# A change to a kernel

A Trainium2 kernel in raw Bass. Each change is traced through the code before it is run; then its result is given, and at the end why.

## The inputs

From the reference program:

~~~python
D_MODEL = 1024
BATCH = 1
SEQ = 256
DEPTH = 2
N_A_LAYERS = DEPTH // 2
N_B_LAYERS = DEPTH - N_A_LAYERS
HEAD_DIM = 64
RWKV_HEADS = D_MODEL // HEAD_DIM
DECAY_LORA = 64
AAA_LORA = 64
GATE_LORA = 160
ATTN_HEADS = D_MODEL // HEAD_DIM
KV_HEADS = 4
GROUP = ATTN_HEADS // KV_HEADS
WINDOW = 128
BLOCK = 128
D_FF = 2816
CONV_WIDTH = 3
RMS_EPS = 1e-6
GN_EPS = 64e-5
NEG_INF = -1e30
N_MIXERS = 2
CHUNK = 128
GMLP_WIDTH = 2 * D_MODEL
GMLP_GROUPS = 8
GMLP_GROUP_DIM = GMLP_WIDTH // GMLP_GROUPS
FOX_HEAD_DIM = 64
FOX_HEADS = D_MODEL // FOX_HEAD_DIM
FOX_WIDTH = FOX_HEADS * FOX_HEAD_DIM
Q_BLOCK = 128
D_FF_2 = 4 * D_MODEL
N_GMLP = (DEPTH + 1) // 2
N_FOX = DEPTH // 2
LN_EPS = 1e-5
_drawn_inputs = setup_inputs
def setup_inputs(seed=0):
    out = dict(first_inputs(seed))
    for name, value in second_inputs(seed + 1).items():
        if name != "x":
            out[name + "_2"] = value
    return out
def setup_inputs(seed=0):
    import zlib
    import numpy as np
    out = dict(_drawn_inputs(seed))
    spreads = {}
    factors = {'w_decay1': 8.0,
     'w_decay2': 8.0,
     'sinks': 5.565,
     'conv_b': 3.408,
     'gmlp_ln_g_2': 8.0,
     'gmlp_ln_b_2': 8.0,
     'fox_q_g_2': 30.947,
     'fox_k_g_2': 33.54,
     'mix_norm_g_2': 5.824,
     'mlp_norm_g_2': 3.805}
    for name, (base, spread) in spreads.items():
        noise = np.random.default_rng([zlib.crc32(name.encode()), seed]).standard_normal(out[name].shape)
        drawn = base * np.exp(spread * noise) if base else spread * noise
        out[name] = __import__('jax').numpy.asarray(drawn.astype(out[name].dtype))
    for name, factor in factors.items():
        out[name] = (out[name] * factor).astype(out[name].dtype)
    return out
~~~

## The kernel

This version passes the check below. Parts that the changes do not touch are left out, as marked.

~~~python
from contextlib import ExitStack
import concourse.bass as bass
from concourse import mybir
ACT = mybir.ActivationFunctionType
ALU = mybir.AluOpType
F32 = mybir.dt.float32
F32R = mybir.dt.float32r
AXX = mybir.AxisListType.X
P = 128
T = 256
NT = T // P
D = 1024
NF = D // P
H = 16
HD = 64
# ... lines 16 to 26 left out
S_R, S_K, S_A, S_W, S_H, S_X, S_MA, S_MB = 0, 2048, 4096, 6144, 8192, 10248, 12296, 14344
# ... lines 28 to 30 left out
AT_S, AT_PT, AT_ST = 12288, 13440, 14208
# ... lines 32 to 36 left out
    slots, at = [], {}
# ... lines 38 to 42 left out
        at[name] = len(slots)
# ... lines 44 to 84 left out
    phase("fo", [d(A["fox_w_out_2"][0], 256 * q) for q in range(4)])
    mlp(1)
    return slots, at
def core_stages():
    def order(text):
        return [(w[:-2], int(w[-2]), int(w[-1])) for w in text.split()]
    return order("""
        kn00 kn10 kn20 kn30 sb00 sb01
        ad00 ad01 bonus00 a200 a201 sk00 y100 a400 y101 a401 sk01 tok00 ya00 ya01 tok01
        rv00 xz00 rv01 xz01 l00 yk00 l01 yk01 lz00 lz01 z200 sb10 z201 sb11
        u00 u01 ad10 ad11 sv00 st00 sv01 st01 a210 sk10 a211 rs10 rs11 y110 a410 sk11 y111 a411
        u10 u11 y00 y01 ys10 ys11 tok10 ya10 tok11 ya11 sv10 st10 sv11 st11 rv10 xz10 rv11 xz11 y10 y11
        l10 yk10 l11 yk11 rs20 lz10 rs21 lz11 z210 ys20 z211 ys21
        sv20 u20 sv21 u21 st20 st21 y20 rs30 rs31 ys30 ys31 u30 u31 y21 y30 y31""")
def build(nc, A, out):
    slots, at = weight_stream(A)
    special = [n for n, s in enumerate(slots) if s[0] in ("L1A", "L1G", "L2", "G2", "KEPT")]
    def unit0(n):
        return 2 * (n - sum(s < n for s in special))
    unit_slot = [(n, j) for n in range(len(slots)) if n not in special for j in range(2)]
    stages = core_stages()
    stage_no = {s: k for k, s in enumerate(stages)}
    with ExitStack() as ctx:
        def sb(name, shape, dt=F32):
# ... lines 109 to 111 left out
        x_sb = sb("x_sb", [P, NT, D])
        xs = sb("xs", [P, NT, D])
        raw = sb("raw", [P, RAW, 2048])
        uhi = sb("uhi", [P, RING, 1024], F32R)
        ulo = sb("ulo", [P, RING, 1024], F32R)
        xn_hi = sb("xn_hi", [P, NF, T], F32R)
        xn_lo = sb("xn_lo", [P, NF, T], F32R)
        xm_hi = sb("xm_hi", [P, NF, T], F32R)
        xm_lo = sb("xm_lo", [P, NF, T], F32R)
        sc_ = sb("scratch", [P, SCRATCH])
        gb = sb("gb", [P, 3, D])
        vec = sb("vec", [P, 640])
        ident = sb("ident", [P, P])
        ones = sb("ones", [P, P])
        bones = sb("bones", [P, P])
        causal = sb("causal", [P, P])
        tm = sb("tm", [P, 6, HD])
        stat = sb("stat", [P, 48])
        epsc = sb("epsc", [P, 4])
        lh = sb("lh", [P, T])
        tg = sb("tg", [P, 2, T])
        sm = sb("sm", [P, 128])
        ps = ctx.enter_context(nc.psum_tensor("ps", [P, 4096], F32))
        def S(off, n=2048):
            return sc_[:, off:off + n]
        def bank(b, n=512, off=0):
            return ps[:, 512 * b + off:512 * b + off + n]
        def acc(tok, half=None, base=0):
            if half is None:
                return ps[:, 512 * base + 1024 * tok:512 * base + 1024 * tok + 1024]
            return bank(base + 2 * tok + half)
# ... lines 143 to 149 left out
        rep = xs[:, 0, 2 * T:2 * T + P]
# ... lines 151 to 157 left out
        fqs = stat[:, 40:41]
        YG = gb[:, 0:2, :]
# ... lines 160 to 162 left out
        def by_head(ap):
            return ap.rearrange("p (h i) -> p h i", i=HD)
        def by_pair(ap):
            return ap.rearrange("p (j u i) -> p j u i", u=2, i=HD)
# ... lines 167 to 170 left out
        def core_buf(g, name):
            r, c = core_at(g)
            return by_head(r[:, c + 512 * CORE_SLOT[name]:c + 512 * CORE_SLOT[name] + 512])
# ... lines 174 to 182 left out
        def ra_view(u, jt, c):
            v = sc_[64 * u:64 * u + 64, 0:16384].rearrange("p (a b) -> p a b", b=8192)
            return v[:, :, T * jt + c.start:T * jt + c.stop]
        def core_kept(n, g, name):
            if n:
                v = f3(S(S_K if name == "ArbT" else S_A))[:, 4 * g:4 * g + 4, 0:P]
                return v.rearrange("p j (u t) -> p j u t", t=HD)
# ... lines 190 to 196 stand in the diff
                   "ya": (("A4", "A4T"), ("A4I", "Y")), "xz": (("A8I", "Y"), ("Y", "A8I")),
                   "l": (("Xn", "AoT"), ("AoT", "Xn")), "lz": (("L", "LT"), ("LTI", "Z")), "z2": (("L2I", "Z1"),)}
# ... lines 199 to 205 stand in the diff
        for k, st in enumerate(stages):
            if st[0] == "st":
                n = stage_no[("sv", st[1], st[2])]
                ring_bank[k], ring_use[k] = ring_bank[n], ring_use[n]
                continue
            free = range(8)
            if k < stage_no[("bonus", 0, 0)] or k > stage_no[("yk", 1, 0)]:
                free = range(4, 8)
            elif k > stage_no[("yk", 0, 0)]:
                free = range(2, 8)
            ring_bank[k] = sorted(free, key=lambda b: ring_last[b])[0:CORE_BANKS.get(st[0], 2)]
            ring_use[k] = []
            for b in ring_bank[k]:
                ring_last[b] = k
                ring_total[b] += 1
                ring_use[k].append(ring_total[b])
        head_cols = xs[:, 0, 0:T].rearrange("p (f c) -> p f c", c=32)
        head_rows = xs[:, 1, :].rearrange("p (f c) -> p f c", c=P)
        k_squares = gb[:, 0:2, :].rearrange("p g (f t) -> p (g f) t", t=T)
        def swa_kz(g, u):
            return S(W_KZ).rearrange("p (g u t) -> p g u t", u=2, t=T)[:, g, u, :]
# ... lines 227 to 285 left out
        core_ps = sem("core_ps")
        moved = [sem(f"moved{b}") for b in range(8)]
# ... lines 288 to 370 left out
        def split_hi(act, m, i=None):
# ... lines 372 to 378 left out
            nc.scalar.activation(ring_unit(uhi, m, n), raw_unit(n, j), ACT.Copy).then_inc(hi_done, 1)
# ... lines 380 to 394 left out
        def mm(o, l, r, start, stop):
            return nc.tensor.matmul(o, l, r, start=start, stop=stop, skip_group_check=True)
# ... lines 397 to 451 left out
        def _(sp):
            for n in range(NT):
                sp.dma_start(x_sb[:, n, :], A["x"][0][P * n:P * n + P, :]).then_inc(x_in[n], 16)
            def load(n, i=None):
# ... lines 456 to 458 left out
                if n >= RAW:
# ... lines 460 to 467 left out
                    if at["v"] <= o < at["v"] + 4:
                        for g in range(2):
                            k = stage_no[("z2", 1, g)]
                            for b, use in zip(ring_bank[k], ring_use[k]):
                                sp.wait_ge(moved[b], use)
                        late = (None, ("u", 2, 0), ("st", 2, 0), ("rs", 3, 1))[o - at["v"]]
                        if late is not None:
                            sp.wait_ge(core_ps, stage_no[late] + 1)
# ... lines 476 to 535 left out
        def _(pool):
            steps = [0]
            def step(ins):
                steps[0] += 1
                ins.then_inc(pool_step, 1)
                pool.wait_ge(pool_step, steps[0])
# ... lines 542 to 605 left out
            def row(dst, src, s):
                n = src.shape[-1]
                pool.dma_start(dst, src.to_broadcast([P, n])).then_inc(s, 16)
# ... lines 609 to 627 left out
            pool.dma_start(S(AT_SINK, H), A["sinks"][0:1, :].to_broadcast([P, H])).then_inc(aux_in, 16)
# ... lines 629 to 634 left out
            pool.dma_start(S(G_LG, 2048), A["gmlp_ln_g_2"][0:1, :].to_broadcast([P, 2048])).then_inc(aux_in, 16)
            pool.dma_start(S(G_LB, 2048), A["gmlp_ln_b_2"][0:1, :].to_broadcast([P, 2048])).then_inc(aux_in, 16)
# ... lines 637 to 664 left out
        def _(pe):
# ... lines 666 to 764 left out
            for tok in range(NT):
                for half in range(2):
                    mm(acc(tok, half), tg0[:, P * tok:P * tok + P], g2[:, 512 * half:512 * half + 512], True, False)
# ... lines 768 to 771 left out
            for tok in range(NT):
                for half in range(2):
                    i = 2 * tok + half
                    last = mm(acc(tok, half), tg1[32 * i:32 * i + 32, P * tok:P * tok + P],
# ... lines 776 to 779 left out
            def wait_moved(stage):
                k = stage_no[stage]
                for b, use in zip(ring_bank[k], ring_use[k]):
                    pe.wait_ge(moved[b], use)
            rt, kt_, bt, at_ = (f3(S(q)) for q in (S_R, S_K, S_A, S_H))
            def core(name, i, g):
                k = stage_no[(name, i, g)]
                for b, use in zip(ring_bank[k], ring_use[k]):
                    if use > 1:
                        pe.wait_ge(moved[b], use - 1)
                    elif b < 4:
                        pe.wait_ge(v_done, 2)
                o = [bank(b) for b in ring_bank[k]]
                halves = [slice(0, 64), slice(64, 128)]
# ... lines 794 to 796 left out
                if name == "bonus":
                    pe.wait_ge(v_done, 2)
                    rk = f3(S(S_W))
                    for tok in range(NT):
                        for f in range(NF):
                            last = mm(o[0][:, 16 * tok + 2 * f:16 * tok + 2 * f + 2], rk[:, f, P * tok:P * tok + P], rks[:, f, :],
                                      True, True)
                elif name in ("sb", "sk"):
                    for j in range(4):
# ... lines 806 to 813 stand in the diff
                    adt = core_buf(g, "AdT")
                    for e in range(8):
                        for h in range(2):
                            hh = halves[h]
                            last = mm(o[0][hh, HD * e:HD * e + HD], adt[hh, e, :], ident[hh, hh], True, True)
                            if e % 2:
                                c = HD * (e // 2)
                                last = mm(o[1][halves[1 - h], c:c + HD], adt[hh, e, :], ident[hh, hh], True, True)
                elif name in CORE_MM:
                    if name == "a2":
                        pe.wait_ge(moved[ring_bank[stage_no[("ad", i, g)]][0]], ring_use[stage_no[("ad", i, g)]][0])
                    if name in CORE_TI:
                        pe.wait_ge(ti_done, ti_stages.index((CORE_TI[name], i, g)) + 1)
                    for j in range(4):
                        for n, (l, r) in enumerate(CORE_MM[name]):
                            for u in range(2):
                                for h in range(2):
                                    e = 2 * j + u
                                    if name == "l":
                                        oo = o[n][halves[h], HD * e:HD * e + HD]
                                    else:
                                        oo = o[u][halves[h ^ u], 256 * n + HD * j:256 * n + HD * j + HD]
                                    last = mm(oo, core_buf(g, l)[halves[h], e, :], core_buf(g, r)[halves[h], e, :], True,
                                              True)
                elif name in ("rv", "yk"):
                    pe.wait_ge(vc_done, i + 1)
                    if name == "yk":
                        for b in (2 * i, 2 * i + 1):
# ... lines 842 to 852 stand in the diff
                            last = nc.tensor.transpose(o[q][:, P * j:P * j + P],
                                                       (bt, kt_)[g][:, 4 * q + j, P * i:P * i + P], ident[:, :])
                else:
                    n, hh, c = i // 2, halves[i % 2], slice(64 * i, 64 * i + 64)
                    if name in ("rs", "ys"):
                        wait_moved(("st", i - 1, g))
                        if name == "rs":
                            wait_moved(("rv", n, g))
                        else:
# ... lines 862 to 877 stand in the diff
                        else:
                            for q in range(2):
                                wait_moved(("tok", n, q))
                        if name == "y":
                            wait_moved(("sb", n, g))
                            pe.wait_ge(core_ps, stage_no[("ys", i, 1) if i else ("yk", n, 1)] + 1)
                        for j in range(4 * g, 4 * g + 4):
# ... lines 885 to 900 stand in the diff
                    pe.wait_ge(mixlo_done, 2)
                    pe.wait_ge(gate_done, 2)
                if k == 1:
                    pe.wait_ge(proj_done, 16)
                    head_sums(k_squares, 4)
                if k == NF - 1:
                    pe.wait_ge(ops_done, 1)
                    core(*stages[4])
                    core(*stages[5])
                if k == 3:
                    pe.wait_ge(krecip_done, 1)
                    spread(k_norm, 4, core_ps)
            d_gemm(pe, "v", xn_hi, xn_lo, before=before_v)
            for st in stages[6:]:
                core(*st)
                if st == ("u", 3, 1):
# ... lines 917 to 919 left out
            for b in range(4, 8):
                pe.wait_ge(moved[b], ring_total[b])
            m = unit0(at["o"])
            for tok in range(NT):
                t = slice(P * tok, P * tok + P)
# ... lines 925 to 928 left out
                for j in range(5):
# ... lines 930 to 934 left out
                    for half in range(2):
                        c = slice(512 * half, 512 * half + 512)
                        mm(acc(tok, half, 4), xn_hi[:, j, t], wh[:, c], j == 0, False)
                        mm(acc(tok, half, 4), xn_hi[:, j, t], wl[:, c], False, False)
                    for half in range(2):
                        c = slice(512 * half, 512 * half + 512)
# ... lines 941 to 1191 left out
        def _(act):
# ... lines 1193 to 1198 left out
            def step(ins):
                steps[0] += 1
                ins.then_inc(act_step, 1)
                act.wait_ge(act_step, steps[0])
# ... lines 1203 to 1209 left out
            def rms(n, tok):
                A_(xs[:, tok, :], x_sb[:, tok, :], ACT.Square, accum_out=stat[:, tok:tok + 1]).then_inc(sq_done, 1)
# ... lines 1212 to 1214 left out
            def out_rms(k, tok, base):
                n = NT * (NT * k + tok)
                s0, s1, s2 = (stat[:, c + tok:c + tok + 1] for c in (8, 28, 30))
                A_(S(1024 * tok, 512), acc(tok, 0, base), ACT.Square, scale=D ** -0.5, accum_out=s0).then_inc(hsq_done, 1)
# ... lines 1219 to 1224 left out
                A_(stat[:, 10 + tok:11 + tok], s2, ACT.Sqrt, bias=s1).then_inc(hrms_done, 1)
# ... lines 1226 to 1240 left out
            def split_x(s, e, g, dst=xn_hi):
                for b in range(4):
# ... lines 1243 to 1245 left out
                    for f in range(2):
                        src = bank(b, T, T * f)
                        sc = 1.0 if g is None else col(g + 2 * b + f)
                        A_(dst[:, 2 * b + f, :], src, ACT.Copy, scale=sc).then_inc(xhi_done, 1)
# ... lines 1250 to 1284 left out
            for f in range(NF):
# ... lines 1286 to 1288 left out
                A_(xn_hi[:, f, :], f3(S(S_W))[:, f, :], ACT.Copy).then_inc(rhi_done, 1)
# ... lines 1290 to 1292 left out
            A_(lh[64:128, :], bank(7, T)[64:128, :], ACT.Copy).then_inc(lora_done, 1)
            def mixhi(k, src, dst):
                act.wait_ge(mix_done, k)
                A_(dst[:, :, :], f3(S(src)), ACT.Copy).then_inc(mixhi_done, 1)
# ... lines 1297 to 1309 left out
            A_(lh[:, :], bank(5, T), ACT.Copy).then_inc(gpart_done, 1)
# ... lines 1311 to 1322 left out
            def gates():
                act.wait_ge(lo_done, unit0(at["kept"] - RAW) + 2)
                for tok in range(NT):
                    act.wait_ge(gate_ps, tok + 1)
                    A_(gate_kept[:, tok, :], acc(tok), ACT.Copy).then_inc(gate_done, 1)
# ... lines 1328 to 1339 left out
            for tok in range(NT):
                A_(bonus_kept[:, tok, :], acc(tok), ACT.Copy).then_inc(v_done, 1)
            def gn_square(n):
                A_(S(S_MA, 1024), acc(n), ACT.Square).then_inc(ysq_done, 1)
            def gn_root(n):
                act.wait_ge(yvar_done, n + 1)
                A_(stat[:, 32:48], stat[:, 16:32], ACT.Sqrt, bias=epsc[:, 1:2], scale=1.0 / HD).then_inc(ystd_done, 1)
            def gated_hi(tok):
                for b in range(2):
                    act.wait_ge(tr_done, 4 + 2 * tok + b + 1)
                    A_(xn_hi[:, 4 * b:4 * b + 4, P * tok:P * tok + P],
                       bank(2 * tok + b).rearrange("p (f t) -> p f t", t=P), ACT.Copy).then_inc(xhi_done, 2)
            core_act = {"a2": ("A2", "A2T"), "a4": ("A4", "A4T"), "xz": ("Xn", "Z")}
            for k, (name, i, g) in enumerate(stages):
                if name not in (*core_act, "ad", "y1", "l", "z2", "rv", "tok", "u", "bonus"):
                    continue
                act.wait_ge(core_ps, k + 1)
                if name == "bonus":
                    A_(sm[:, 16:48], bank(ring_bank[k][0], 32), ACT.Copy).then_inc(bon_done, 1)
                    act.sem_inc(moved[ring_bank[k][0]], 1)
                    continue
                for q, b in enumerate(ring_bank[k]):
                    o = bank(b)
                    if name == "ad":
                        if q:
                            continue
                        ins = A_(core_buf(g, "Ad"), by_head(o), ACT.Copy)
                    elif name in core_act:
                        ins = A_(core_two(g, core_act[name], q), two(b), ACT.Copy)
                    elif name == "l":
                        ins = A_(core_buf(g, ("L", "LT")[q]), by_head(o), ACT.Copy)
                    elif name == "y1":
                        ins = A_(core_buf(g, "Y").rearrange("p (j u) t -> p j u t", u=2)[:, :, q, :],
                                 by_head(o[:, 0:256]), ACT.Copy)
# ... lines 1374 to 1385 stand in the diff
                if (name, i, g) == ("l", 1, 1):
                    gn_root(0)
                if (name, i, g) == ("u", 2, 1):
                    upto(28)
            gated_hi(0)
            act.wait_ge(core_ps, len(stages))
            gn_square(1)
# ... lines 1393 to 1398 left out
            def conv_ffn(l):
                m0, HP0 = unit0(at[f"ffn{l}"]), l * NP1
                caf = [S(C_A, 512).rearrange("p (f t) -> p f t", t=T), S(C_B, 512).rearrange("p (f t) -> p f t", t=T)]
                def taps(q, i=None):
# ... lines 1403 to 1405 left out
                    for part in range(2):
                        for t in range(2):
                            k = part * 22 + 2 * q + t
                            w = vec[:, bass.ds(V_CW + (3 * l + 2) * 44 + k + c, 1)]
                            last = A_(caf[part][:, t, :], bank(4 + 2 * (q % 2) + part, T, T * t), ACT.Copy, scale=w)
# ... lines 1411 to 1418 left out
                def hid_hi(q, i=None):
# ... lines 1420 to 1423 left out
                    A_(hid(xm_hi, ffn_buf(q)), S(C_H, 512).rearrange("p (f t) -> p f t", t=T), ACT.Copy)\
# ... lines 1425 to 1453 left out
            for tok in range(NT):
# ... lines 1455 to 1457 left out
                A_(S(W_V + 256 * tok, 256), bank(4 + tok, 256, 256), ACT.Copy).then_inc(v_done, 1)
                act.sem_inc(proj_done, 1)
                proj_q[0] += 1
            def swa_keys():
                for b in range(2):
                    act.wait_ge(kt_ps, b + 1)
                    kz = S(W_KZ).rearrange("p (g u t) -> p g u t", u=2, t=T)
                    A_(kz[0:64, 2 * b:2 * b + 2, 0, :], f3(bank(b))[0:64], ACT.Copy).then_inc(kz_done, 1)
            proj("q", f3(S(W_Q)), scale=SCALE, between=swa_keys)
            warm(ACT.Exp)
            def attention(a, name, fox):
                N0, m0 = 16 * a, unit0(at[name])
                st = S(AT_ST, 160).rearrange("p (h k) -> p h k", k=10)
                def half_hi(s):
                    for b in range(2):
                        act.wait_ge(att_ot, 4 * a + 2 * s + b + 1)
                        f = 4 * s + 2 * b
                        A_(xn_hi[:, f:f + 2, :], f3(bank(2 * s + b)), ACT.Copy).then_inc(att_ohi, 1)
                for h in range(H):
# ... lines 1477 to 1481 left out
                    A_(pt[:, 128:384], pt[:, 128:384], ACT.Exp, bias=st[:, h, 3:4],
                       accum_out=st[:, h, 5:6]).then_inc(att_exp, 1)
# ... lines 1484 to 1498 left out
            for h in range(2):
                upto(m + 8 * h + 11)
                act.wait_ge(unit_done, m + 8 * h + 8)
                for tok in range(NT):
                    A_(vg[:, tok, 1024 * h:1024 * h + 1024], acc(tok, base=4 - 4 * h), ACT.Gelu_apprx_tanh,
                       accum_out=stat[:, 16 + 2 * tok + h:17 + 2 * tok + h]).then_inc(gv_done, 1)
# ... lines 1505 to 1507 left out
            for tok in range(NT):
                A_(S((C_A, G_U + 2048)[tok], 2048), vg[:, tok, :], ACT.Square, bias=stat[:, 20 + tok:21 + tok],
                   accum_out=stat[:, 22 + tok:23 + tok]).then_inc(gsq_done, 1)
                upto(mu_ + 5 + tok)
            act.wait_ge(gsq_done, 2)
            A_(stat[:, 24:26], stat[:, 22:24], ACT.Sqrt, bias=epsc[:, 2:3], scale=1.0 / 2048).then_inc(gstd_done, 1)
# ... lines 1514 to 1518 left out
            def gate_hi(q):
# ... lines 1520 to 1522 left out
                A_(hid(xm_hi, q % 3), S(C_H, 512).rearrange("p (f t) -> p f t", t=T), ACT.Copy).then_inc(hhi_done, 1)
# ... lines 1524 to 1563 left out
            def head_squares(m, base):
                act.wait_ge(unit_done, m + 8)
                for tok in range(NT):
                    A_(S(F_V + D * tok, D), acc(tok, base=base), ACT.Square).then_inc(fsq_done, 1)
# ... lines 1568 to 1602 left out
            for tok in range(NT):
                A_(S(F_G + D * tok, D), acc(tok, base=4), ACT.Sigmoid).then_inc(fgate_done, 1)
# ... lines 1605 to 1608 left out
            A_(S(F_V, D), acc(0), ACT.Copy).then_inc(v_done, 1)
# ... lines 1610 to 1614 left out
        def _(dve):
# ... lines 1616 to 1621 left out
            def step(ins):
                steps[0] += 1
                ins.then_inc(dve_step, 1)
                dve.wait_ge(dve_step, steps[0])
                return ins
            TT, TS, STT = nc.vector.tensor_tensor, nc.vector.tensor_scalar, nc.vector.scalar_tensor_tensor
# ... lines 1628 to 1635 left out
            def norm(n, nxt_units=None):
                for tok in range(NT):
                    dve.wait_ge(rms_done, NT * n + tok + 1)
                    step(nc.vector.reciprocal(stat[:, 4 + tok:5 + tok], stat[:, 2 + tok:3 + tok]))
                    for c in ((slice(0, D),), (slice(0, D // 2), slice(D // 2, D)))[tok]:
                        TS(xs[:, tok, c], x_sb[:, tok, c], stat[:, 4 + tok:5 + tok], None, ALU.mult).then_inc(xs_done, 1)
# ... lines 1642 to 1652 left out
            def out_norm(n, nxt_units, k, row, loads, base=0):
                dve.wait_ge(gb_in[row], 16 * loads)
                for tok, (s, v) in enumerate(((tok_ps, n), (unit_done, nxt_units))):
                    dve.wait_ge(s, v)
                    TT(xs[:, tok, 512:1024], acc(tok, 1, base), gb[:, row, 512:1024], ALU.mult).then_inc(hg_half, 1)
# ... lines 1658 to 1694 left out
            def mixlo(k, src, hi, lo):
                dve.wait_ge(mixhi_done, k)
                TT(lo[:, :, :], f3(S(src)), hi[:, :, :].bitcast(F32), ALU.subtract).then_inc(mixlo_done, 1)
# ... lines 1698 to 1741 left out
            TT(S(S_MA).rearrange("p (k t) -> p k t", t=HD), G4,
               sm[:, 48:80].unsqueeze(2).to_broadcast([P, 4 * NF, HD]), ALU.subtract).then_inc(dd_done, 1)
# ... lines 1744 to 1772 left out
            dve.wait_ge(core_ps, 4)
            for q in range(4):
                kk = f3(S(S_H))[:, 2 * q:2 * q + 2, :]
                TT(kk, kk, f3(bank(4 + q)), ALU.mult).then_inc(moved[4 + q], 1)
            upto(22)
            for q in range(4):
                dve.wait_ge(moved[4 + q], 1)
# ... lines 1780 to 1787 left out
            def b16(ap):
                return ap.unsqueeze(2).to_broadcast([P, H, HD])
            def center(n):
# ... lines 1791 to 1793 left out
                mean = stat[:, 16 + 16 * n:32 + 16 * n]
                step(nc.vector.tensor_reduce(mean, h16(v), AXX, ALU.add))
                step(TS(mean, mean, 1.0 / HD, None, ALU.mult))
                TT(h16(xs[:, n, :]), h16(v), b16(mean), ALU.subtract).then_inc(vc_done, 1)
# ... lines 1798 to 1801 left out
            def bonus_add(n):
                dve.wait_ge(gb_in[2], 16)
                TT(bonus_kept[:, n, :], bonus_kept[:, n, :], gb[:, 2, :], ALU.add).then_inc(gnb_done, 1)
# ... lines 1805 to 1807 left out
                step(TT(bonus_kept[:, n, :], bonus_kept[:, n, :], gate_kept[:, n, :], ALU.mult))
            def gain_gate(n):
                dve.wait_ge(gb_in[2], 32)
                step(TT(gate_kept[:, n, :], gate_kept[:, n, :], gb[:, 2, :], ALU.mult))
            def gn_sums(n):
                dve.wait_ge(ysq_done, n + 1)
                nc.vector.tensor_reduce(stat[:, 16:32], h16(S(S_MA, 1024)), AXX, ALU.add).then_inc(yvar_done, 1)
# ... lines 1815 to 1824 stand in the diff
                for c in (slice(0, D),) if n == 0 else (slice(0, D // 2), slice(D // 2, D)):
                    TT(YG[:, n, c], YG[:, n, c], bonus_kept[:, n, c], ALU.add).then_inc(y_done, 1)
            def gated_lo(tok):
                for b in range(2):
                    dve.wait_ge(xhi_done, 4 * tok + 2 * b + 2)
                    c = slice(P * tok, P * tok + P)
                    TT(xn_lo[:, 4 * b:4 * b + 4, c], bank(2 * tok + b).rearrange("p (f t) -> p f t", t=P),
                       xn_hi[:, 4 * b:4 * b + 4, c].bitcast(F32), ALU.subtract).then_inc(xlo_done, 2)
            def beside(stage):
# ... lines 1834 to 1836 left out
                elif stage == ("sb", 1, 1):
                    bonus_times(0)
                    bonus_times(1)
                elif name == "sk" and i == 1:
                    bonus_add(g)
                elif name == "ya" and i == 1:
                    bonus_gate(g)
                elif name == "st" and i == 1:
                    gain_gate(g)
                elif stage == ("rs", 2, 1):
                    gn_sums(0)
                elif stage == ("lz", 1, 1):
                    gn_scale(0)
                    gn_gain(0)
                elif stage == ("st", 2, 1):
                    gn_bonus(0)
                    upto(25)
                elif stage == ("rs", 3, 1):
                    upto(27)
            def heads8(mask):
                return tm[:, mask:mask + 1, :].to_broadcast([P, 4, HD])
            def half_heads(ap, u):
                return ap.rearrange("p (j u) t -> p j u t", u=2)[:, :, u, :]
            def eye(heads):
                return tm[:, 4:5, :].to_broadcast([P, heads, HD])
            for k, (name, i, g) in enumerate(stages):
                if name not in ("sb", "sk", "ad", "a2", "a4", "ya", "l", "lz", "rs", "st"):
                    continue
                o = [bank(b) for b in ring_bank[k]]
                if name == "ad":
                    dve.wait_ge(moved[ring_bank[k][0]], ring_use[k][0])
                    TT(half_heads(core_buf(g, "Y"), 0), half_heads(core_buf(g, "Ad"), 0), eye(4), ALU.add)
                    TT(half_heads(core_buf(g, "Y"), 1), by_head(o[1][:, 0:256]), eye(4), ALU.add)\
                        .then_inc(moved[ring_bank[k][1]], 1)
                    continue
                if name in ("a2", "a4", "l"):
                    for b, use in zip(ring_bank[k], ring_use[k]):
                        dve.wait_ge(moved[b], use)
                    dst, a = {"a2": ("A2I", "A2T"), "a4": ("A4I", "A4T"), "l": ("LTI", "LT")}[name]
                    TT(core_buf(g, dst), core_buf(g, a), eye(8), ALU.add).then_inc(ti_done, 1)
                    continue
                dve.wait_ge(core_ps, k + 1)
                if name in ("ya", "lz"):
                    names = {"ya": ("A8I", "Y"), "lz": ("L2I", "Z1")}[name]
                    for u in range(2):
                        TT(core_two(g, names, u), two(ring_bank[k][u]),
                           tm[:, 4:6, :].unsqueeze(2).to_broadcast([P, 2, 4, HD]), ALU.add)\
                            .then_inc(moved[ring_bank[k][u]], 1)
                    beside((name, i, g))
                    continue
                if name in ("sb", "sk"):
                    v = [o[u].rearrange("p (j k t) -> p j k t", k=2, t=HD) for u in range(2)]
                    if name == "sb":
# ... lines 1890 to 1892 left out
                    for u in range(2):
                        if name == "sk":
                            dst = core_keys()[:, g].rearrange("p (j u) k t -> p j u k t", u=2)[:, :, u]
                            ins = TT(dst, v[u], tm[:, 0:2, :].unsqueeze(1).to_broadcast([P, 4, 2, HD]), ALU.mult)
                        else:
                            TT(half_heads(core_buf(g, "AoT"), u), v[u][:, :, 1, :], heads8(3), ALU.mult)
                            ins = TT(core_kept(i, g, "ArbT")[:, :, u, :], v[u][:, :, 0, :], heads8(0), ALU.mult)
                        ins.then_inc(moved[ring_bank[k][u]], 1)
# ... lines 1901 to 1911 stand in the diff
                if name == "st":
                    js = slice(4 * g, 4 * g + 4)
                    scale = eS[:, js, i:i + 1].to_broadcast([P, 4, HD])
                    if i == 0:
                        ins = TT(S0[:, js], o8[:, js], scale, ALU.mult)
                    else:
                        step(TT(S0[:, js], o8[:, js], S0[:, js], ALU.add))
                        ins = TT(S0[:, js], S0[:, js], scale, ALU.mult)
                ins.then_inc(moved[ring_bank[k][0]], 1)
# ... lines 1921 to 1933 left out
            def conv_ffn(l):
                m0, HP0 = unit0(at[f"ffn{l}"]), l * NP1
                c_ = [S(C_A, 512).rearrange("p (f t) -> p f t", t=T), S(C_B, 512).rearrange("p (f t) -> p f t", t=T)]
                def taps(q, i=None):
                    k, c = (0, 0) if i is None else (2 * i, 4 * i)
                    for back in (1, 2):
                        for part in range(2):
                            dve.wait_ge(tap_mid if back == 1 else tap_one,
                                        2 * k + 2 * (HP0 + q) + 1 + part)
                            for t in range(2):
# ... lines 1944 to 1946 left out
                                last = STT(o, bank(4 + 2 * (q % 2) + part, T, T * t)[:, 0:T - back], w, o,
                                           ALU.mult, ALU.add)
# ... lines 1949 to 1993 left out
            def attention(a, name, fox):
                N0, m0 = 16 * a, unit0(at[name])
                st = S(AT_ST, 160).rearrange("p (h k) -> p h k", k=10)
# ... lines 1997 to 2019 left out
                for h in range(H + 2):
                    if h < H:
# ... lines 2022 to 2030 left out
                        if fox:
                            TS(st[:, h, 2:4], st[:, h, 0:2], -1.0, None, ALU.mult).then_inc(att_nm, 1)
# ... lines 2033 to 2072 left out
            TS(stat[:, 20:22], stat[:, 20:22], -1.0 / 2048, None, ALU.mult).then_inc(gvar_done, 1)
# ... lines 2074 to 2135 left out
            TT(S(F_V), xn_hi[:, :, :].bitcast(F32).rearrange("p f t -> p (f t)"),
               xn_lo[:, :, :].bitcast(F32).rearrange("p f t -> p (f t)"), ALU.add).then_inc(xsum_done, 1)
# ... lines 2138 to 2174 left out
            nc.vector.tensor_tensor_scan(S(F_CUM, T)[0:H, :], ones[0:H, 0:1].to_broadcast([H, T]), z, 0.0,
                                         ALU.mult, ALU.add).then_inc(cum_done, 1)
# ... lines 2177 to 2181 left out
            copy(S(F_V + D, D), acc(1)).then_inc(v_done, 1)
# ... lines 2183 to 2208 left out
~~~

## The check

Each version is built for the chip and then run in the instruction-level simulator with its race detector on. The run must end, and the outputs must be finite and agree with the reference within bounds. A version can fail by a data race, a semaphore race, a deadlock, NaN or inf, wrong values, a read of memory that it has not written, or a refusal by the build. The simulator fills memory that was never written with NaN and refuses most reads of bytes that still belong to an earlier tile.

## Change 1, to the kernel above

~~~diff
--- before.py
+++ after.py
@@ -190,7 +190,7 @@
             r = S(S_W + 512 * (g + 1), 512) if name == "TT" else                 raw[:, (at["v"] + 2 * g + 1) % RAW, 1536:2048]
             return r.rearrange("p (j u t) -> p j u t", u=2, t=HD)
         def core_u(n):
-            return S(S_X + 1024 * n, 1024)
+            return S(S_X + 1024 * n, 1024).rearrange("p (c j i) -> p c j i", c=2, i=HD)
         def core_tok(n, k):
             return S(S_X + 2048 + 2048 * n + 1024 * k, 1024)
         CORE_MM = {"a2": (("AdT", "Ad"), ("Ad", "AdT")), "y1": (("A2I", "Y"),), "a4": (("A2T", "A2"), ("A2", "A2T")),
@@ -199,7 +199,7 @@
         CORE_NEED = {"y1": ["ad"], "a4": ["a2"], "ya": ["y1", "a4"], "xz": ["ya"], "l": ["xz", "sb"],
                      "lz": ["l", "xz"], "z2": ["lz"], "rv": ["sk"], "yk": ["sk"]}
         CORE_TI = {"y1": "a2", "ya": "a4", "lz": "l"}
-        CORE_BANKS = {"rv": 1, "u": 1, "sv": 1, "bonus": 1, "kn": 1, "y": 0, "ys": 0, "yk": 0}
+        CORE_BANKS = {"rs": 1, "u": 1, "sv": 1, "bonus": 1, "kn": 1, "y": 0, "ys": 0, "yk": 0}
         ti_stages = [st for st in stages if st[0] in ("a2", "a4", "l")]
         ring_bank, ring_use, ring_total = {}, {}, [0] * 8
         ring_last = [-8, -7, -6, -5, -12, -11, -10, -9]
@@ -806,8 +806,9 @@
                         jt = 4 * g + j
                         for h in range(2):
                             for u in range(2):
-                                hh, c = (h + u) % 2, slice(128 * i + 64 * ((h + u) % 2), 128 * i + 64 * ((h + u) % 2) + 64)
-                                last = mm(o[u][halves[hh], 128 * j:128 * j + 128],
+                                hh = h if name == "sb" else (h + u) % 2
+                                c = slice(128 * i + 64 * hh, 128 * i + 64 * hh + 64)
+                                last = mm(o[u][halves[hh ^ u if name == "sb" else hh], 128 * j:128 * j + 128],
                                           (bt if name == "sb" else kt_)[halves[u], jt, c], ra_view(u, jt, c), True, True)
                 elif name == "ad":
                     pe.wait_ge(adt_done, 2 * i + g + 1)
@@ -842,11 +843,22 @@
                             pe.wait_ge(moved[b], ring_total[b])
                     for e in range(8):
                         head = 8 * g + e
-                        for hh in halves:
-                            oo = o[0][hh, HD * e:HD * e + HD] if name == "rv" else                                 bank(2 * i + e % 2)[hh, HD * (head // 2):HD * (head // 2) + HD]
+                        for h, hh in enumerate(halves):
+                            u = e % 2
+                            if name == "rv":
+                                oo = o[h][halves[h ^ u], HD * (e // 2):HD * (e // 2) + HD]
+                            else:
+                                oo = bank(2 * i + u)[halves[h ^ u], HD * (head // 2):HD * (head // 2) + HD]
                             last = mm(oo, core_keys()[hh, g, e, int(name == "rv"), :],
                                       xs[hh, i, HD * head:HD * head + HD], name == "rv" or head < 2,
                                       name == "rv")
+                elif name == "tok" and g == 0:
+                    for jt in range(NF):
+                        for h in range(2):
+                            for u in range(2):
+                                hu = halves[u]
+                                last = mm(o[u][halves[h ^ u], HD * jt:HD * jt + HD],
+                                          bt[hu, jt, P * i + 64 * h:P * i + 64 * h + 64], ident[hu, hu], True, True)
                 elif name == "tok":
                     for q in range(2):
                         for j in range(4):
@@ -862,16 +874,21 @@
                             pe.wait_ge(core_ps, stage_no[("yk", n, 1)] + 1)
                         for j in range(4 * g, 4 * g + 4):
                             for u in range(2):
-                                oo = o[u] if name == "rs" else bank(2 * n + u)
-                                last = mm(oo[hh, HD * j:HD * j + HD], (at_ if name == "rs" else rt)[halves[u], j, c],
+                                ho = halves[(i % 2) ^ u]
+                                if name == "rs":
+                                    oo = o[0][ho, HD * (j - 4 * g):HD * (j - 4 * g) + HD]
+                                else:
+                                    oo = bank(2 * n + u)[ho, HD * j:HD * j + HD]
+                                last = mm(oo, (at_ if name == "rs" else rt)[halves[u], j, c],
                                           S0[halves[u], j, :], name == "rs", name == "rs")
                     elif name == "u":
                         wait_moved(("z2", n, g))
                         wait_moved(("rs", i, g) if i else ("rv", n, g))
-                        for e in range(8):
-                            head = 8 * g + e
-                            last = mm(o[0][hh, HD * e:HD * e + HD], core_kept(n, g, "TT")[hh, e // 2, e % 2, :],
-                                      by_head(core_u(n))[hh, head, :], True, True)
+                        for j in range(4):
+                            for u in range(2):
+                                ho = halves[(i % 2) ^ u]
+                                last = mm(o[0][ho, HD * j:HD * j + HD], core_kept(n, g, "TT")[ho, j, u, :],
+                                          core_u(n)[ho, i % 2, 4 * g + j, :], True, True)
                     else:
                         if name != "sv":
                             wait_moved(("u", i, g))
@@ -885,16 +902,17 @@
                             for u in range(2):
                                 head = 2 * j + u
                                 hc = slice(HD * head, HD * head + HD)
-                                V, U = xs[hh, n, hc], core_u(n)[hh, hc]
+                                ho = halves[(i % 2) ^ u]
+                                V, U = xs[hh, n, hc], core_u(n)[ho, i % 2, j, :]
                                 if name == "y":
-                                    oo = bank(2 * n + u)[hh, HD * j:HD * j + HD]
-                                    last = mm(oo, core_kept(n, j // 4, "ArbT")[hh, j % 4, u, :], U, False, True)
+                                    oo = bank(2 * n + u)[ho, HD * j:HD * j + HD]
+                                    last = mm(oo, core_kept(n, j // 4, "ArbT")[ho, j % 4, u, :], U, False, True)
                                 else:
                                     oo = o[0][halves[u], HD * j:HD * j + HD]
                                     if name == "sv":
                                         last = mm(oo, core_tok(n, 1)[hh, hc], V, j == 4 * g, False)
                                     else:
-                                        last = mm(oo, core_tok(n, 0)[hh, hc], U, False, True)
+                                        last = mm(oo, core_tok(n, 0)[ho, hc], U, False, True)
                 last.then_inc(core_ps, 1)
             def before_v(k):
                 if k == 0:
@@ -1374,12 +1392,13 @@
                     elif name == "z2":
                         ins = A_(core_kept(i, g, "TT")[:, :, q, :], by_head(o[:, 0:256]), ACT.Copy)
                     elif name == "rv":
-                        ins = A_(core_u(i)[:, 512 * g:512 * g + 512], o, ACT.Copy)
+                        ins = A_(core_u(i)[:, q, 4 * g:4 * g + 4, :], by_head(o[:, 0:256]), ACT.Copy)
+                    elif name == "tok" and g == 0:
+                        ins = A_(by_pair(core_tok(i, 0))[:, :, q, :], by_head(o), ACT.Copy)
                     elif name == "tok":
                         ins = A_(core_tok(i, g)[:, 512 * q:512 * q + 512], o, ACT.Copy)
                     else:
-                        hh = slice(64 * (i % 2), 64 * (i % 2) + 64)
-                        ins = A_(core_u(i // 2)[hh, 512 * g:512 * g + 512], o[hh, :], ACT.Copy)
+                        ins = A_(core_u(i // 2)[:, i % 2, 4 * g:4 * g + 4, :], by_head(o[:, 0:256]), ACT.Copy)
                     ins.then_inc(moved[b], 1)
                 if (name, i, g) == ("l", 1, 0):
                     gn_square(0)
@@ -1815,10 +1834,13 @@
             def gn_scale(n):
                 dve.wait_ge(ystd_done, n + 1)
                 step(nc.vector.reciprocal(stat[:, 16:32], stat[:, 32:48]))
-                step(TT(by_pair(YG[:, n, :]).rearrange("p j u i -> p u j i"),
-                        acc(n).rearrange("p (u j i) -> p u j i", u=2, i=HD),
-                        stat[:, 16:32].rearrange("p (u j) -> p u j", u=2).unsqueeze(3).to_broadcast([P, 2, 8, HD]),
-                        ALU.mult))
+                a = acc(n).rearrange("p (u j i) -> p u j i", u=2, i=HD)
+                root = stat[:, 16:32].rearrange("p (u j) -> p u j", u=2).unsqueeze(3).to_broadcast([P, 2, 8, HD])
+                TT(by_pair(YG[:, n, :])[:, :, 0, :], a[:, 0], root[:, 0], ALU.mult)
+                for q in range(2):
+                    ho, hi = slice(64 * q, 64 * q + 64), slice(64 - 64 * q, 128 - 64 * q)
+                    last = TT(by_pair(YG[:, n, :])[ho, :, 1, :], a[hi, 1], root[hi, 1], ALU.mult)
+                step(last)
             def gn_gain(n):
                 step(TT(YG[:, n, :], YG[:, n, :], gate_kept[:, n, :], ALU.mult))
             def gn_bonus(n):
@@ -1901,11 +1923,8 @@
                     beside((name, i, g))
                     continue
                 if name == "rs":
-                    hh = slice(64 * (i % 2), 64 * (i % 2) + 64)
-                    js = slice(4 * g, 4 * g + 4)
-                    for u in range(2):
-                        r = by_pair(core_u(i // 2))[hh, js, u, :]
-                        TT(r, r, by_head(o[u])[hh, js], ALU.add).then_inc(moved[ring_bank[k][u]], 1)
+                    r = core_u(i // 2)[:, i % 2, 4 * g:4 * g + 4, :]
+                    TT(r, r, by_head(o[0][:, 0:256]), ALU.add).then_inc(moved[ring_bank[k][0]], 1)
                     beside((name, i, g))
                     continue
                 o8 = by_head(o[0])
~~~

### Trace

1. Hunks in order.
- `core_u(n)`: the same 1024 columns, now viewed `[p, c=2, j=8, i=64]`.
- `CORE_BANKS`: `rv` takes two ring banks and `rs` one; `ring_bank`, `ring_use` and the `moved[b]` totals shift.
- `sb`: output partitions become `halves[h ^ u]`; `sk` is unchanged.
- `rv`/`yk`: outputs `o[h][halves[h ^ u]]` and `bank(2*i+u)[halves[h ^ u]]`; a new `tok`, `g == 0` branch of identity matmuls.
- `rs`/`ys`/`u`: output half `ho = halves[(i % 2) ^ u]`; `rs` writes `o[0]` only.
- `y`/`st`: operands are read at `ho`; `sv` still reads at `hh`.
- ScalarE copies for `rv`, `tok`, `u`.
- `gn_scale`: three `TT`s.
- VectorE `rs`: one add, one `moved` increment.

2. Ring counts. Does each bank use still get one increment? ScalarE loops `for q, b in enumerate(ring_bank[k])` and ends with `ins.then_inc(moved[b], 1)`, so `rv` increments both banks. `rs` increments `moved[ring_bank[k][0]]`, its only bank. An `sv` bank stays held until `st` is moved, so can a stage in between pick it and hang? `sv00 st00`, `sv01 st01`, `sv10 st10` and `sv11 st11` are adjacent. For `sv20 u20 sv21 u21 st20 st21`, `free = range(4, 8)` and four one-bank stages take the four least recent banks, all distinct. `rs30` then takes the bank of `sv20` and waits on `st20`, which precedes it. No cycle forms.

3. Layout of `core_u`. `rv`, g=0: e=0,h=0 writes `o[0][0:64, 0:64]`; e=1,h=0 writes `o[0][64:128, 0:64]`; e=7,h=1 writes `o[1][0:64, 192:256]`. Both banks are filled on 128 partitions over columns 0:256, the range `by_head(o[:, 0:256])` reads. The copy lands in `core_u(i)[:, q, 4g:4g+4, :]`, so chunk c of head 2j+u sits at partitions `halves[c ^ u]`, index `[c, j]`. `u` reads `core_u(n)[ho, i % 2, 4*g+j, :]` and `y`/`st` read `[ho, i % 2, j, :]` with j in 4g..4g+3: the same addresses. The first read is covered by `wait_moved(("rv", n, g))`, which loops over both banks. `rs`, i=1,g=1: j=4,u=0 writes `o[0][64:128, 0:64]`, and j=7,u=1 writes `o[0][0:64, 192:256]`, matching the VectorE add. The index map agrees throughout.

4. Parity of `TT` and `ArbT`. `sb` now places odd heads on swapped halves, so `ArbT` and `AoT` are swapped for u=1, and `y` reads `ArbT[ho, ...]` accordingly. Each `CORE_MM` stage except `l` applies `h ^ u`. Flipping the `sb` outputs flips every later buffer, so `TT`, formerly read at `hh`, now sits at `ho`, as `u` reads it. The writer of `AdT` and the contents of `tm` are in lines left out.

5. New `tok` branch. `bt[hu, jt, 64 columns]` against `ident[hu, hu]` gives a 64×64 block; jt=7 ends at column 512 of one bank. Bank `o[u]` receives only row tile u. `by_pair(core_tok(i, 0))[:, :, q, :]` puts pair j, parity q at columns `HD*(2j+q)`, which is `hc` in `st`. All operands are fp32 SBUF with a PSUM output, and `wait_moved(("tok", n, q))` in `sv` precedes the read.

6. Row tiles against banks. The Trainium skill, "PSUM — Partial Sum Buffer", states that two TensorE writes from different row tiles of one tiling mode into one bank and quadrant collide, and that software must synchronise them. The new pairs:
- `rv`: bank h, rows h only.
- `sb`: bank u, rows u only.
- `u`: rows `ho`, output `ho`; two row tiles share the bank on disjoint quadrants.
- `rs`: rows u, output `ho`; disjoint quadrants likewise. The page measured other engine pairs clean on different quadrants, while the vendor's wording for row tiles names the whole bank, so these two carry a residual doubt.
- `yk` writes `bank(2i+1)[halves[h^1]]` from rows h; `ys` writes it from rows u after `pe.wait_ge(core_ps, stage_no[("yk", n, 1)] + 1)`; `y` follows `pe.wait_ge(core_ps, stage_no[("ys", i, 1) if i else ("yk", n, 1)] + 1)`. `y20` writes `halves[u]` and `ys30` writes `halves[1^u]`, which are separate quadrants. These waits order the differing row tiles.

7. `sv` and `st` share a bank: `ring_bank[k], ring_use[k] = ring_bank[n], ring_use[n]`. Both write `oo = o[0][halves[u], HD*j:HD*j+HD]`. For i=0,g=0, `hh` is 0:64. `sv00` reads `core_tok(n, 1)[hh, hc]` and `V` at `hh`, so all eight matmuls use rows 0:64; its last, j=3,u=1, writes partitions 64:128, columns 192:256. `st00` now reads `core_tok(n, 0)[ho, hc]` and `U` at `ho`. At j=0,u=1, `ho` is 64:128, so its second matmul uses rows 64:128 and writes partitions 64:128, columns 0:64 of the same bank, bytes that `sv00` wrote from rows 0:64. Before the change both stages used `hh`.

Does anything order them? The waits of `st00` are the ring wait `moved[b] >= use - 1`, already passed by `sv00`, and `wait_moved(("u", i, g))`. `u00` is issued before `sv00` (`u00 u01 ad10 ad11 sv00 st00`), so its evacuation says nothing about `sv00`. The `core_ps` wait in this branch sits under `if name == "y":`. `sv00` increments `core_ps`, and TensorE does not wait on it before `st00`. The Trainium skill, "TensorE: Matmul & The Clock Gate", states that matmuls start and end in program order but that different row groups overlap a few nanoseconds apart. The branch is fully printed between the diff and the listing. Two row tiles therefore write one bank and quadrant pair with no semaphore between them. The same holds for `sv01 st01`, `sv10 st10` and `sv11 st11`. For i=2, `u20` is issued after `sv20`, so its `moved` wait may cover that pair.

8. Accumulation flags. `yk` starts on `head < 2`: head 0 opens both halves of bank 2i and head 1 both halves of bank 2i+1; later writes find cleared or set bits as intended. `rs`, `rv`, `u` and `tok` are single start-and-stop matmuls. `sv` opens each half at `j == 4*g`.

9. `gn_scale`. Each `TT` has one PSUM input, `a[hi, 1]`, and one SBUF input, `root[hi, 1]`, both starting at `hi`; the output starts at `ho`. The refusal NCC_IBIR297 compares SBUF inputs, and only one exists here. The variances come from `acc(n)` in the same swapped layout, so `root[hi, 1]` fits, and the write to `ho` restores token order. The three writes to `YG` are disjoint, and `step(last)` precedes `gn_gain` on a strict FIFO queue. Whether the builder accepts the shifted output partition, the Trainium skill does not say.

10. Weighing. Ring counts, layouts and flags close. The shifted output in step 9 is only a possible refusal, and the disjoint-quadrant sharing in step 6 only a residual doubt. Step 7 is a missing order present on every schedule, first met at `st00`, j=0,u=1, against `sv00`. The run is expected to stop there with a PSUM bank conflict between two row tiles, reported as a data race.

Verdict before the run: it fails with a data race (chance of passing: 14 in 100).

### Result

The version failed with a data race.

~~~text
PsumBankConflict: PSUM bank conflict (core 0): PE WRITE(ps) and the earlier PE WRITE(ps) both use PSUM bank 5, partitions 64-95, and nothing orders them: the earlier instruction is PE instruction #1358 and engine PE is only synchronized with PE instructions through #1294. PSUM collision: two Tensor Engine matmuls from different row tiles (stationary operands at SBUF partitions 0 and 64, tiling mode 64x64) write the same PSUM bank quadrant (partitions 64-127 and 64-127) without ordering. The PE array runs different row tiles of one tiling mode concurrently; on trn2 this is NRT error 1004 (PSUM_COLLISION) at 4 or more fp32 columns per matmul and silently wrong sums at 1-2 columns.
Prior Instruction I-2293 :  PE Matmult out=[dt.float32@ps_set+264896:[[4096, 64], [1, 64]]] in=[dt.float32@xs_set+448:[[2048, 64], [1, 64]], dt.float32@scratch_set+13768:[[16392, 64], [1, 64]]] start_tensor_calc=False stop_tensor_calc=False tile_size=(64, 64) tile_position=(0, 64)  update:S[core_ps]++1
Current Instruction I-2297 :  PE Matmult out=[dt.float32@ps_set+264704:[[4096, 64], [1, 64]]] in=[dt.float32@scratch_set+1059336:[[16392, 64], [1, 64]], dt.float32@scratch_set+1061448:[[16392, 64], [1, 64]]] start_tensor_calc=False stop_tensor_calc=True tile_size=(64, 64) tile_position=(64, 64) 
~~~

## Trying a fix

Step 7 found this fault. In the message, I-2293 is the last matmul of `sv00`, stationary operand at partition 0; I-2297 is the second of `st00`, at partition 64. Both write bank 5, partitions 64-127. `st` needs a wait on the `core_ps` increment of `sv`.

~~~diff
--- before.py
+++ after.py
@@ -893,4 +893,6 @@
                         if name != "sv":
                             wait_moved(("u", i, g))
+                            if name == "st":
+                                pe.wait_ge(core_ps, stage_no[("sv", i, g)] + 1)
                         else:
                             for q in range(2):
~~~

Each `sv` increments `core_ps` on its last matmul, so the new wait finishes every `sv` write before `st` changes row tile. The count is already issued on the same engine, so no deadlock arises, and later increments follow the wait or the counted ones. Inside `st` the two row tiles use disjoint halves. The remaining risk is a second fault in the shared banks of `u` and `rs`, or in `gn_scale`. Chance of passing: 85 in 100.

The patched version passed the check.

The run confirms that the added wait removes the reported conflict and that no second fault stood behind it in the check; the patched version was not run on a chip. The patch cures the fault. It gives up the overlap between the end of `sv` and the start of `st`, and keeps the whole change. For `st20` and `st21` the wait is redundant: each already waits for the copy of a `u` stage issued after its `sv`.

## Why change 1 failed

The rule is the one that step 6 states: two TensorE writes from different row tiles of one tiling mode into one bank and quadrant must be synchronised by software. Before the change `sv` and `st` both read at `hh`, so they used one row tile and queue order was enough.

The matmuls write 64 fp32 columns each, so on a chip an overlap raises error 1004.

The trace in hindsight. Step 7 decided it: it named both instructions of the message. Its "may cover" for i=2 can be made firm. ScalarE copies `u20` only after `act.wait_ge(core_ps, k + 1)`, and `u20` follows `sv20` on TensorE, so the `u` wait covers that pair. The pairs `sv01 st01`, `sv10 st10` and `sv11 st11` follow from the code; the message reports only `sv00 st00`.

Step 4 rested on left-out lines (the writer of `AdT`, the contents of `tm`) for its parity argument. In step 9, "Each `TT`" is too wide: it holds for the two in the loop, while the first `TT` reads `a[:, 0]` and `root[:, 0]` and writes with no shift of partitions.

The patched version leaves those lines, `gn_scale`, `u` and `rs` unchanged. For the check, its pass settles the parity, the shifted output partition doubted in step 9 (the build accepted it) and the disjoint-quadrant sharing doubted in step 6. For a chip, the step 6 doubt stays open. It also applies inside `st`, which step 6 did not list: `st` now reads from two row tiles and writes disjoint halves of one bank.

To carry over. When a change moves a matmul's operands to another row tile, or its output to another bank or quadrant, list every other matmul that writes the same PSUM bank and quadrant, accumulation partners first. Where their row tiles now differ within one tiling mode, look for a semaphore wait or an explicit drain that orders them, directly or through another engine as for i=2, because program order on TensorE does not separate them.
